# A change to a kernel

A Trainium2 kernel in raw Bass for eight cores. Each change is traced through the code before it is run; then its result is given, and at the end why.

## The inputs

From the reference program:

~~~python
D_MODEL = 1024
BATCH = 8
SEQ = 4096
DEPTH = 1
MIX_WIDTH = D_MODEL
ATT_HEAD_DIM = 64
ATT_HEADS = (MIX_WIDTH // 2) // ATT_HEAD_DIM
ATT_KV_HEADS = max(1, ATT_HEADS // 4)
ATT_GROUP = ATT_HEADS // ATT_KV_HEADS
ATT_SCALE = ATT_HEAD_DIM ** -0.5
WINDOW = 128
BLOCK = WINDOW
N_BUCKETS = 32
MAX_DISTANCE = 128
HG_DK = 128
HG_DV = 128
HG_HEADS = (MIX_WIDTH // 2) // HG_DV
CHUNK = 64
N_EXPERTS = 32
TOP_K = 4
D_FF = D_MODEL
SWIGLU_LIMIT = 7.0
SWIGLU_ALPHA = 1.702
EPS = 1e-5
ATT_Q = ATT_HEADS * ATT_HEAD_DIM
ATT_KV = ATT_KV_HEADS * ATT_HEAD_DIM
HG_K = HG_HEADS * HG_DK
HG_V = HG_HEADS * HG_DV
OUT_IN = ATT_Q + HG_V
IN_SIZES = (ATT_Q, ATT_KV, ATT_KV, HG_K, HG_K, HG_V, HG_V)
IN_COLS = sum(IN_SIZES)
IN_SPLITS = tuple(sum(IN_SIZES[:j + 1]) for j in range(len(IN_SIZES) - 1))
kernel_name = 'hymba_swa_sink_hgrn2_moe_adaln'
def setup_inputs(seed: int = 0) -> dict:
    key = jax.random.key(seed)
    ks = jax.random.split(key, 24)
    f32 = jnp.float32
    L = DEPTH
    def nrm(k, shape, scale):
        return scale * jax.random.normal(k, shape, f32)
    return {
        'x': nrm(ks[0], (BATCH, SEQ, D_MODEL), 1.0),
        'c': nrm(ks[1], (BATCH, D_MODEL), 1.0),
        'w_ada': nrm(ks[2], (L, D_MODEL, 6 * D_MODEL), 0.5 * D_MODEL ** -0.5),
        'b_ada': nrm(ks[3], (L, 6 * D_MODEL), 0.02),
        'g_mix': 1.0 + nrm(ks[4], (L, D_MODEL), 0.02),
        'w_in': nrm(ks[5], (L, D_MODEL, IN_COLS), D_MODEL ** -0.5),
        'b_in': nrm(ks[6], (L, IN_COLS), 0.02),
        'attn_sinks': nrm(ks[7], (L, ATT_HEADS), 0.5),
        'rel_bias': nrm(ks[8], (N_BUCKETS, ATT_HEADS), 0.5),
        'hg_lb': nrm(ks[9], (L + 1, HG_K), 1.0),
        'hg_norm_w': 1.0 + nrm(ks[10], (L, HG_DV), 0.02),
        'w_out': nrm(ks[11], (L, OUT_IN, D_MODEL), OUT_IN ** -0.5),
        'b_out': nrm(ks[12], (L, D_MODEL), 0.02),
        'g_ffn': 1.0 + nrm(ks[13], (L, D_MODEL), 0.02),
        'w_router': nrm(ks[14], (L, D_MODEL, N_EXPERTS), D_MODEL ** -0.5),
        'b_router': nrm(ks[15], (L, N_EXPERTS), 0.01),
        'w_gate_up': nrm(ks[16], (L, N_EXPERTS, D_MODEL, 2 * D_FF), D_MODEL ** -0.5),
        'b_gate_up': nrm(ks[17], (L, N_EXPERTS, 2 * D_FF), 0.02),
        'w_down': nrm(ks[18], (L, N_EXPERTS, D_FF, D_MODEL), D_FF ** -0.5),
        'b_down': nrm(ks[19], (L, N_EXPERTS, D_MODEL), 0.02),
        'g_final': 1.0 + nrm(ks[20], (D_MODEL,), 0.02),
    }
~~~

## The kernel

This version passes the check below. Parts that the changes do not touch are left out, as marked.

~~~python
import contextlib
import math
import numpy as np
import concourse.bass as bass
import concourse.mybir as mybir
from concourse.bass_utils import run_bass_kernel_spmd
F32 = mybir.dt.float32
BF16 = mybir.dt.bfloat16
AF = mybir.ActivationFunctionType
ALU = mybir.AluOpType
AX = mybir.AxisListType
D = 1024
NE = 32
EPS = 1e-5
ATT_SCALE = 64 ** -0.5
IN_COLS = 2816
NEG = -30000.0
PV_C, PV_GMIX, PV_GFFN, PV_BADA, PV_BIN, PV_BQ, PV_LB, PV_NW, PV_SINK, PV_BGU = 0, 8, 16, 24, 72, 94, 98, 106, 107, 111
NPV = PV_BGU + 512
TT = 256
STRIDE = 4096
NS = TT // 128
MAXT = 4 * 4096 // TT + NE // 2
I32 = mybir.dt.int32
# ... lines 25 to 27 left out
OP_NS = {"pe": 230, "act": 620, "dve": 700, "pool": 1270, "sp": 80}
LAT_NS = {"pe": 250, "act": 180, "dve": 120, "pool": 180, "sp": 0}
class Sched:
    STREAMS = ("pe", "act", "dve", "pool", "sp")
    def __init__(self):
        self.ops = {s: [] for s in self.STREAMS}
        self.last_write = {}
        self.readers = {}
        self.dma_counts = {}
        self.last_dma = {}
        self.recorded = []
    def add(self, stream, fn, r=(), w=(), dma=None, ns=None, lat=None, act_set=None):
        op = _Op()
        op.ns = ns if ns is not None else (950 if stream == "pool" and dma else OP_NS[stream])
        op.lat = lat if lat is not None else (4000 if dma else LAT_NS[stream])
        op.act_set, op.n = act_set, len(self.recorded)
        self.recorded.append(op)
        op.stream, op.fn, op.dma, op.sig, op.tok = stream, fn, dma is not None, False, None
        pr = [x for x in r if x.startswith("pb")]
        if pr:
            r = [x for x in r if not x.startswith("pb")]
            w = list(w) + pr
        deps = {}
        for x in r:
            d = self.last_write.get(x)
            if d is not None:
                deps[id(d)] = (d, True)
        for x in w:
            d = self.last_write.get(x)
            if d is not None and id(d) not in deps:
                deps[id(d)] = (d, False)
            for rd in self.readers.get(x, ()):
                if id(rd) not in deps:
                    deps[id(rd)] = (rd, False)
        op.deps = []
        op.after = [d for d, raw in deps.values()]
        op.chain = None
        if dma is not None:
            if dma in self.last_dma and id(self.last_dma[dma]) not in deps:
                op.chain = self.last_dma[dma]
            self.last_dma[dma] = op
        for d, raw in deps.values():
            if d.dma or d.stream != stream or op.dma:
                need = True
            else:
                need = stream != "pe"
            if need:
                op.deps.append(d)
                d.sig = True
        for x in r:
            self.readers.setdefault(x, []).append(op)
        for x in w:
            self.last_write[x] = op
            self.readers[x] = []
        if op.dma:
            c = self.dma_counts.get(dma, 0) + 16
            self.dma_counts[dma] = c
            op.tok = (("dma", dma), c)
        self.ops[stream].append(op)
        return op
    def hop(self, op, user):
        if user.chain is op or (user.stream == op.stream == "pe"):
            return 0
        return op.lat
    def links(self):
        before = [sorted({d.n for d in op.after} | ({op.chain.n} if op.chain is not None else set())) for op in self.recorded]
        users = [[] for _ in before]
        for i, ids in enumerate(before):
            for d in ids:
                users[d].append(i)
        return before, users
# ... lines 99 to 137 left out
    def order(self, rounds):
        ops = self.recorded
        before, users = self.links()
        def hop(i, u):
            return self.hop(ops[i], ops[u])
        path = [0] * len(ops)
        for i in range(len(ops) - 1, -1, -1):
            path[i] = ops[i].ns + max([hop(i, u) + path[u] for u in users[i]], default=0)
        best = None
        rank = [-x for x in path]
        for r in range(rounds):
            seq, end = self.place(before, users, hop, rank, True)
            if best is None or max(end) < best[0]:
                best = (max(end), seq)
            if r + 1 < rounds:
                _, back = self.place(users, before, lambda i, u: hop(u, i), [-x for x in end], False)
                rank = [-x for x in back]
        self.ops = {s: [ops[i] for i in best[1] if ops[i].stream == s] for s in self.STREAMS}
        return best[0]
    def emit(self, nc, es, tag):
        for s in self.STREAMS:
            c = 0
            for op in self.ops[s]:
                if not op.dma and op.sig:
                    c += 1
                    op.tok = (("eng", s), c)
        keys = [("eng", s) for s in self.STREAMS] + [("dma", k) for k in self.dma_counts]
        sems = {}
        for k in keys:
            sems[k] = es.enter_context(nc.semaphore("%s_%s_%s" % (tag, k[0], k[1])))
        with nc.Block() as block:
            sched = self
            def run_stream(s, eng):
                waited = {}
                for op in sched.ops[s]:
                    need = {}
                    for d in op.deps:
                        k, v = d.tok
                        if k[0] == "dma" and k[1].startswith("T:"):
                            v = sched.dma_counts[k[1]]
                        if need.get(k, 0) < v:
                            need[k] = v
                    for k, v in need.items():
                        if waited.get(k, 0) < v:
                            eng.wait_ge(sems[k], v)
                            waited[k] = v
                    ins = op.fn(eng)
                    if op.dma:
                        ins.then_inc(sems[op.tok[0]], 16)
                    elif op.sig:
                        ins.then_inc(sems[op.tok[0]], 1)
                if s == "sp":
                    for k, c in sched.dma_counts.items():
                        if waited.get(("dma", k), 0) < c:
                            eng.wait_ge(sems[("dma", k)], c)
            @block.tensor
            def _(e):
                run_stream("pe", e)
            @block.scalar
            def _(e):
                run_stream("act", e)
            @block.vector
            def _(e):
                run_stream("dve", e)
            @block.gpsimd
            def _(e):
                run_stream("pool", e)
            @block.sync
            def _(e):
                run_stream("sp", e)
def moe(nc, keep, WG0, WD0, gt2bc, AB, pv, identb, cnt, pad, w_gu, w_dn, hs, ys):
    with contextlib.ExitStack() as es:
        def sb(name, shape, dt=F32):
            return es.enter_context(nc.sbuf_tensor(name, list(shape), dt))
        def sem(name):
            return keep.enter_context(nc.semaphore("m_" + name))
        NW = 3
        WG = [WG0]
        WD = [WD0]
        for i in range(1, NW):
            WG.append(sb("WG%d" % i, [128, 8, 2 * D], BF16))
            WD.append(sb("WD%d" % i, [128, 8, D], BF16))
        hrow = sb("hrow", [128, NS, D], BF16)
        hTm = sb("hTm", [128, 8, TT], BF16)
        aTm = sb("aTm", [128, 8, TT], BF16)
        GB = sb("GB", [128, 2, TT])
        UB = sb("UB", [128, 3, TT])
        SB_ = sb("SB", [128, 2, TT])
        XB = sb("XB", [128, 2, TT])
        Y = sb("Y", [128, NS, D])
        ZT = sb("ZT", [128, D], BF16)
        PG = [es.enter_context(nc.psum_tensor("pg%d" % i, [128, 512], F32)) for i in range(2)]
        PT = [es.enter_context(nc.psum_tensor("pt%d" % i, [128, 4, TT], BF16)) for i in range(2)]
        PD = [es.enter_context(nc.psum_tensor("pd%d" % i, [128, 512], F32)) for i in range(2 * NS)]
        zr, hld, hfree, hTr, tr_, gur, guf, gr, sgr, dv, actr, dr, yr, yst, wf = [
            sem(n) for n in ("zr", "hld", "hfree", "hTr", "tr", "gur", "guf", "gr", "sgr", "dv", "actr", "dr", "yr", "yst", "wf")]
        wl, wd, fl = [[sem("%s%d" % (n, i)) for i in range(NW + 1)] for n in ("wl", "wd", "fl")]
        def take(e, s, n=1):
            e.wait_ge(s, n).then_inc(s, -n)
        def free(e, v):
            h = v.val
            if isinstance(h, bass.RegisterHandles):
                h = h.handles[0]
            e.free_register(h)
        def each_tile(e, regs, ex, body):
            for reg, c in zip(regs, (NE + ex, 2 * NE + ex)):
                e.reg_load(reg, cnt[0:1, c:c + 1])
            with e.If_ne(regs[0], 0):
                with e.Fori(0, regs[0]) as i:
                    body(NS)
                free(e, i)
            e.end_ifs()
            with e.If_ne(regs[1], 0):
                body(1)
            e.end_ifs()
        def counts(e):
            return e.alloc_register("nfull"), e.alloc_register("nhalf")
        with nc.Block() as block:
            @block.sync
            def _(e):
                regs = counts(e)
                row = e.alloc_register("row")
                def load(ns):
                    w = ns * 128
                    take(e, hfree)
                    v = e.snap(row, min_val=0, max_val=NE * STRIDE - w)
                    e.dma_start(out=hrow[:, 0:ns, :], in_=hs[bass.DynSlice(v, w), :].rearrange("(s p) c -> p s c", p=128)).then_inc(hld, 16)
                    vc = e.get_value_cache()
                    free(e, vc.lookup(v * D))
                    free(e, vc.lookup(v * D * 2))
                    free(e, v)
                    e.reg_add(row, row, w)
                e.wait_ge(zr, 1)
                for ex in range(NE):
                    e.wait_ge(fl[ex % (NW + 1)], 16 * (ex // (NW + 1) + 1))
                    e.reg_mov(row, ex * STRIDE)
                    each_tile(e, regs, ex, load)
                take(e, hfree)
                e.dma_start(out=hrow[:, 0, :], in_=hs[0:128, :]).then_inc(hld, 16)
            def transposes(e):
                take(e, hld, 16)
                for sub in range(NS):
                    for kc in range(8):
                        ins = e.transpose(out=PT[kc // 4][:, kc % 4, sub * 128:(sub + 1) * 128], in_=hrow[:, sub, kc * 128:(kc + 1) * 128], identity=identb[:, :])
                ins.then_inc(tr_, 1)
            @block.tensor
            def _(e):
                regs = counts(e)
                e.wait_ge(zr, 1)
                transposes(e)
                for ex in range(NE):
                    W, WDs = WG[ex % NW], WD[ex % NW]
                    def body(ns):
                        w = ns * 128
                        take(e, hTr)
                        for c in range(8):
                            take(e, guf)
                            for gu in range(2):
                                for kc in range(8):
                                    ins = e.matmul(PG[c % 2][:, gu * w:(gu + 1) * w], lhsT=W[:, kc, c * 256 + gu:c * 256 + 256:2], rhs=hTm[:, kc, 0:w],
                                                   start=(kc == 0), stop=(kc == 7))
                            ins.then_inc(gur, 1)
                        transposes(e)
                        for kc in range(8):
                            take(e, actr)
                            for sub in range(ns):
                                for dh in range(2):
                                    ins = e.matmul(PD[sub * 2 + dh][:, :], lhsT=aTm[:, kc, sub * 128:(sub + 1) * 128],
                                                   rhs=WDs[:, kc, dh * 512:(dh + 1) * 512], start=(kc == 0), stop=(kc == 7))
                        ins.then_inc(dr, 1)
                    loads = ex // NW + (1 if ex % NW else 0)
                    if loads:
                        e.wait_ge(wl[ex % NW], 64 * loads)
                        e.wait_ge(wd[ex % NW], 32 * loads)
                    each_tile(e, regs, ex, body)
            def evict_T(e):
                take(e, tr_)
                for kc in range(8):
                    ins = e.activation(out=hTm[:, kc, :], in_=PT[kc // 4][:, kc % 4, :], func=AF.Identity,
                                       scale=AB[:, 16 + kc:17 + kc], bias=AB[:, 24 + kc:25 + kc])
                ins.then_inc(hTr, 1)
                e.sem_inc(hfree, 1)
            @block.scalar
            def _(e):
                regs = counts(e)
                row = e.alloc_register("yrow")
                e.reg_mov(row, 0)
                e.sem_inc(hfree, 1)
                evict_T(e)
                def body(ns):
                    w = ns * 128
                    for c in range(8):
                        take(e, gr)
                        e.activation(out=SB_[:, c % 2, 0:w], in_=GB[:, c % 2, 0:w], func=AF.Sigmoid, scale=1.702).then_inc(sgr, 1)
                    evict_T(e)
                    take(e, yr)
                    v = e.snap(row, min_val=0, max_val=MAXT * TT - w)
                    e.dma_start(out=ys[bass.DynSlice(v, w), :].rearrange("(s p) c -> p s c", p=128), in_=Y[:, 0:ns, :]).then_inc(yst, 16)
                    vc = e.get_value_cache()
                    free(e, vc.lookup(v * D))
                    free(e, vc.lookup(v * D * 4))
                    free(e, v)
                    e.reg_add(row, row, w)
                for ex in range(NE):
                    each_tile(e, regs, ex, body)
                e.wait_ge(yst, 16)
            @block.vector
            def _(e):
                regs = counts(e)
                e.sem_inc(guf, 2)
                e.sem_inc(yst, 16)
                for ex in range(NE):
                    def body(ns):
                        w = ns * 128
                        def mul_sig(c):
                            take(e, sgr)
                            e.tensor_tensor(out=XB[:, c % 2, 0:w], in0=GB[:, c % 2, 0:w], in1=SB_[:, c % 2, 0:w], op=ALU.mult).then_inc(dv, 1)
                        def act_out(c):
                            take(e, dv)
                            e.scalar_tensor_tensor(out=aTm[:, c, 0:w], in0=UB[:, c % 3, 0:w], scalar=8.0, in1=XB[:, c % 2, 0:w],
                                                   op0=ALU.min, op1=ALU.mult).then_inc(actr, 1)
                        for c in range(8):
                            bc = PV_BGU + ex * 16 + c * 2
                            if c >= 2:
                                act_out(c - 2)
                            take(e, gur)
                            e.tensor_scalar(GB[:, c % 2, 0:w], PG[c % 2][:, 0:w], pv[:, bc:bc + 1], 7.0, op0=ALU.add, op1=ALU.min).then_inc(gr, 1)
                            e.tensor_scalar(UB[:, c % 3, 0:w], PG[c % 2][:, w:2 * w], pv[:, bc + 1:bc + 2], -6.0, op0=ALU.add, op1=ALU.max).then_inc(guf, 1)
                            if c >= 1:
                                mul_sig(c - 1)
                        mul_sig(7)
                        act_out(6)
                        act_out(7)
                        take(e, yst, 16)
                        take(e, dr)
                        for sub in range(ns):
                            for dh in range(2):
                                ins = e.tensor_tensor(out=Y[:, sub, dh * 512:(dh + 1) * 512], in0=PD[sub * 2 + dh][:, :],
                                                      in1=gt2bc[:, dh * 512:(dh + 1) * 512], op=ALU.mult)
                        ins.then_inc(yr, 1)
                    each_tile(e, regs, ex, body)
                    e.sem_inc(wf, 1)
            @block.gpsimd
            def _(e):
                def load_w(ex):
                    b = ex % NW
                    for q in range(4):
                        e.dma_start(out=WG[b][:, 2 * q:2 * q + 2, :],
                                    in_=w_gu[ex, q * 256:(q + 1) * 256, :].rearrange("(k p) n -> p k n", p=128)).then_inc(wl[b], 16)
                    for q in range(2):
                        e.dma_start(out=WD[b][:, 4 * q:4 * q + 4, :],
                                    in_=w_dn[ex, q * 512:(q + 1) * 512, :].rearrange("(k p) n -> p k n", p=128)).then_inc(wd[b], 16)
                e.memset(hrow[:, 1, :], 0.0)
                e.memset(ZT[:, :], 0.0).then_inc(zr, 1)
                def fill(ex):
                    e.indirect_dma_start(out=hs, out_offset=bass.IndirectOffsetOnAxis(ap=pad[:, ex:ex + 1], axis=0),
                                         in_=ZT[:, :], in_offset=None).then_inc(fl[ex % (NW + 1)], 16)
                e.wait_ge(zr, 1)
                fill(0)
                for ex in range(NE):
                    if ex >= NW:
                        e.wait_ge(wf, ex - NW + 1)
                    if ex:
                        load_w(ex)
                    if ex + 1 < NE:
                        fill(ex + 1)
def final(nc, keep, acc, ys, gfin, b_dn, cst, gt2bc, comb, W4a, IDa, POSa, adj, iota_e, out, SEQ):
    S = Sched()
    NB = 5
    NG = 5
    NT = SEQ // 128
    with contextlib.ExitStack() as es:
        def sb(name, shape, dt=F32):
            return es.enter_context(nc.sbuf_tensor(name, list(shape), dt))
        XF = sb("XF", [128, NB, D])
        G = sb("G", [128, NG * 4, D])
        OF = sb("OF", [128, 2, D])
        SQ = sb("SQf", [128, D], BF16)
        gfbc = sb("gfbc", [128, D])
        st = sb("st", [128, 3 * NB])
        OH = sb("OHf", [128, 4 * (NT - 1), NE])
        PF = sb("PF", [128, NT, 4])
        PI = sb("PI", [128, NT, 4], I32)
        bdn = sb("bdn", [32, D])
        idf = sb("idf", [128, 128])
        CT = sb("CTf", [32, 2, 128])
        PC = [es.enter_context(nc.psum_tensor("pc%d" % i, [128, 512], F32)) for i in range(2)]
        PF2 = [es.enter_context(nc.psum_tensor("pf%d" % i, [128, 512], F32)) for i in range(4)]
        S.add("sp", lambda e: e.dma_start(out=bdn[:, :], in_=b_dn), w=["bdn"], dma="bdn")
        S.add("sp", lambda e: e.dma_start(out=idf[:, :], in_=cst[:, 0:128]), w=["idf"], dma="idf")
        S.add("sp", lambda e: e.dma_start(out=gfbc[:, :], in_=gfin.partition_broadcast(128)), w=["gf"], dma="gf")
        def rows_of(t0, t1):
            n4 = 4 * (t1 - t0)
            oh = OH[:, 0:n4, :]
            ida, pf, pi, pos = [a[:, t0:t1, :].rearrange("p t k -> p (t k)") for a in (IDa, PF, PI, POSa)]
            pin = ["PI%d" % t for t in range(t0, t1)]
            S.add("dve", lambda e: e.tensor_tensor(out=oh, in0=iota_e.unsqueeze(1).to_broadcast([128, n4, NE]),
                                                   in1=ida.unsqueeze(2).to_broadcast([128, n4, NE]), op=ALU.is_equal), w=["OH"])
            S.add("dve", lambda e: e.tensor_tensor(out=oh, in0=oh, in1=adj[:, :].unsqueeze(1).to_broadcast([128, n4, NE]), op=ALU.mult),
                  r=["OH"], w=["OH"])
            S.add("dve", lambda e: e.tensor_reduce(out=pf, in_=oh, axis=AX.X, op=ALU.add), r=["OH"], w=["PF"])
            S.add("dve", lambda e: e.tensor_tensor(out=pi, in0=pf, in1=pos, op=ALU.add), r=["PF"], w=pin)
        def load(t):
            b = t % NB
            S.add("sp", lambda e: e.dma_start(out=XF[:, b, :], in_=acc[t * 128:(t + 1) * 128, :]), w=["X%d" % b], dma="x%d" % b)
        def gather(t):
            for k in range(4):
                gk = (t % NG) * 4 + k
                S.add("pool", lambda e, k=k, gk=gk: e.indirect_dma_start(out=G[:, gk, :], out_offset=None, in_=ys,
                                                                         in_offset=bass.IndirectOffsetOnAxis(ap=PI[:, t, k:k + 1], axis=0)),
                      r=["PI%d" % t], w=["G%d" % gk], dma="g%d" % gk)
        def bias(t):
            p = t % 2
            S.add("pe", lambda e: e.transpose(out=PC[p][0:32, 0:128], in_=comb[:, t, :], identity=idf[:, :]), r=["idf"], w=["pbc%d" % p])
            S.add("act", lambda e: e.copy(out=CT[:, p, :], in_=PC[p][0:32, 0:128]), r=["pbc%d" % p], w=["CT%d" % p])
            for dh in range(2):
                q = 2 * p + dh
                S.add("pe", lambda e, dh=dh, q=q: e.matmul(PF2[q][:, :], lhsT=CT[:, p, :], rhs=bdn[:, dh * 512:(dh + 1) * 512], start=True, stop=True),
                      r=["CT%d" % p, "bdn"], w=["pbf%d" % q])
        def combine(t):
# ... lines 458 to 463 left out
            for k in range(4):
                gk = (t % NG) * 4 + k
                S.add("dve", lambda e, k=k, gk=gk: e.scalar_tensor_tensor(out=XF[:, b, :], in0=G[:, gk, :], scalar=W4a[:, t, k:k + 1],
                                                                          in1=XF[:, b, :], op0=ALU.mult, op1=ALU.add),
                      r=["G%d" % gk, "X%d" % b], w=["X%d" % b])
            S.add("act", lambda e: e.activation(out=SQ[:, :], in_=XF[:, b, :], func=AF.Square, accum_out=ss), r=["X%d" % b], w=["SQ", "ss%d" % b])
            S.add("act", lambda e: e.activation(out=rs, in_=ss, func=AF.Ln, scale=1.0 / D, bias=EPS), r=["ss%d" % b], w=["rs%d" % b])
            S.add("act", lambda e: e.activation(out=rstd, in_=rs, func=AF.Exp, scale=-0.5), r=["rs%d" % b], w=["rt%d" % b])
        def finish(t):
            b, o = t % NB, t % 2
            rstd = st[:, 3 * b + 2:3 * b + 3]
            S.add("dve", lambda e: e.scalar_tensor_tensor(out=OF[:, o, :], in0=XF[:, b, :], scalar=rstd, in1=gfbc[:, :], op0=ALU.mult, op1=ALU.mult),
                  r=["X%d" % b, "rt%d" % b, "gf"], w=["O%d" % o])
            S.add("act", lambda e: e.dma_start(out=out[t * 128:(t + 1) * 128, :], in_=OF[:, o, :]), r=["O%d" % o], w=["out%d" % t], dma="o%d" % o)
        rows_of(0, 1)
        rows_of(1, NT)
        S.add("dve", lambda e: e.tensor_tensor(out=bdn[:, :], in0=bdn[:, :], in1=gt2bc[0:32, :], op=ALU.mult), r=["bdn"], w=["bdn"])
        for t in range(min(NB, NT)):
            load(t)
        for t in range(min(NG, NT)):
            gather(t)
        bias(0)
        for t in range(NT):
            if t + 1 < NT:
                bias(t + 1)
            combine(t)
            if t + NG < NT:
                gather(t + NG)
            if t >= 1:
                finish(t - 1)
                if t - 1 + NB < NT:
                    load(t - 1 + NB)
        finish(NT - 1)
        S.emit(nc, keep, "f")
def build(SEQ=4096):
    nc = bass.Bass("TRN2", target_bir_lowering=False)
    NGRP = SEQ // 1024
    def din(name, shape):
        return nc.dram_tensor(name, list(shape), F32, kind="ExternalInput").ap()
# ... lines 503 to 515 left out
    brt = din("brt", [1, NE])
    w_gu = din("w_gu", [NE, D, 2 * D])
    w_dn = din("w_dn", [NE, D, D])
    b_dn = din("b_dn", [NE, D])
    gfin = din("gfin", [1, D])
    out = nc.dram_tensor("out", [SEQ, D], F32, kind="ExternalOutput").ap()
    scr = nc.dram_tensor("scr", [8, 2, 256], F32, kind="Internal").ap()
    hs = nc.dram_tensor("hs", [NE * STRIDE, D], BF16, kind="Internal").ap()
    ys = nc.dram_tensor("ys", [MAXT * TT, D], F32, kind="Internal").ap()
    acc = nc.dram_tensor("acc", [SEQ, D], F32, kind="Internal").ap()
    S = Sched()
    lane_stack = []
    def A(stream, fn, r=(), w=(), dma=None, **kw):
        if lane_stack:
            lane_stack[-1].append((stream, fn, tuple(r), tuple(w), dma, kw))
        else:
            S.add(stream, fn, r=r, w=w, dma=dma, **kw)
    def record(*calls):
        lane_stack.append([])
        for f, *args in calls:
            f(*args)
        return lane_stack.pop()
    def weave(*lanes):
        lanes = [ln for ln in lanes if ln]
        pos = [0] * len(lanes)
        while True:
            live = [i for i in range(len(lanes)) if pos[i] < len(lanes[i])]
            if not live:
                break
            i = min(live, key=lambda j: pos[j] / len(lanes[j]))
            stream, fn, r, w, dm, kw = lanes[i][pos[i]]
            A(stream, fn, r=r, w=w, dma=dm, **kw)
            pos[i] += 1
    with contextlib.ExitStack() as keep, contextlib.ExitStack() as es:
        def sbk(name, shape, dt=F32):
            return keep.enter_context(nc.sbuf_tensor(name, list(shape), dt))
        def sb(name, shape, dt=F32):
            return es.enter_context(nc.sbuf_tensor(name, list(shape), dt))
        def psum(name, shape, dt=F32):
            return es.enter_context(nc.psum_tensor(name, list(shape), dt))
        NTOK = SEQ // 128
        NSL = SEQ // 512
        gt2bc = sbk("gt2bc", [128, D])
        pv = sbk("pv", [128, NPV])
        identb = sbk("identb", [128, 128], BF16)
        cnt = sbk("cnt", [1, 3 * NE], I32)
        W4a = sbk("W4a", [128, NTOK, 4])
        IDa = sbk("IDa", [128, NTOK, 4])
        POSa = sbk("POSa", [128, NTOK, 4])
        cst2t = sbk("cst2t", [128, 256])
        adj = sbk("adj", [128, NE])
        AB = sbk("AB", [128, 32])
        comb = sbk("comb", [128, NTOK, NE])
        pad = sbk("pad", [128, NE], I32)
        WG0 = sbk("WG0", [128, 8, 2 * D], BF16)
        WD0 = sbk("WD0", [128, 8, D], BF16)
        flat = WG0[:, :, :].rearrange("p a b -> p (a b)")
        HG = flat[:, 0:12288].bitcast(F32).rearrange("p (a b) -> p a b", b=512)
# ... lines 574 to 579 left out
        RING = 4
        Wd = sb("Wd", [128, 8, D], BF16)
        G2 = sb("G2", [128, 9, 512])
        AT = sb("AT", [128, 2, 512])
        den = sb("den", [128, 2, 256])
        PTb = sb("PTb", [128, 4, 512], BF16)
        BS = sb("BS", [128, 7, 512], BF16)
        XSb = sb("XSb", [128, 4, 512], BF16)
        E = sb("E", [128, 2, 8, 128])
# ... lines 589 to 609 left out
        KDT = sb("KDT", [128, 4, 128], BF16)
        state = sb("state", [128, 4, 128])
        ST = sb("ST", [128, 7, 128])
        statebf = sb("statebf", [128, 4, 128], BF16)
        SBF = sb("SBF", [128, 7, 128], BF16)
# ... lines 615 to 617 left out
        PB = [psum("pb%d" % i, [128, 512]) for i in range(7)]
        PBh = psum("pbh", [128, 1024], BF16)
        N0, N1, S0, AV, G0, G1, R0 = range(7)
        def pbn(i):
            return "pb%d" % i
        lbd, lb, oml, esink = sm[:, 8:12], sm[:, 12:16], sm[:, 16:20], sm[:, 20:24]
        def rings(n):
            c = [0]
            def nxt():
                c[0] += 1
                return (c[0] - 1) % n
            return nxt
# ... lines 630 to 633 left out
        def dma(eng, out_, in_, r=(), w=(), key=None, **kw):
            A(eng, lambda e: e.dma_start(out=out_, in_=in_), r=r, w=w, dma=key, **kw)
        def v3(ap, c=4):
            return ap.rearrange("p (c q) -> p c q", c=c)
        def lowp(fn):
            def g(e):
                with nc.allow_low_precision("sum of masked terms with one non-zero, or small integers"):
                    return fn(e)
            return g
        def hg(i):
            return HG[:, i, :]
        def g2(i):
            return G2[:, i, :]
        HGN = ["hg%d" % i for i in range(12)]
# ... lines 648 to 687 left out
        HIN = ["hiA0", "hiA1"]
# ... lines 689 to 767 left out
        def stats(xt, xres, junk, jres, col, tag):
            c0 = sm[:, col:col + 1]
            A("act", lambda e: e.activation(out=junk, in_=xt, func=AF.Square, accum_out=c0), r=xres, w=jres + ["ss" + tag], ns=1250)
            A("act", lambda e: e.activation(out=c0, in_=c0, func=AF.Ln, scale=1.0 / D, bias=EPS), r=["ss" + tag], w=["ss" + tag], ns=200, act_set="ex")
            A("act", lambda e: e.activation(out=c0, in_=c0, func=AF.Exp, scale=-0.5), r=["ss" + tag], w=["ss" + tag], ns=200, act_set="ex")
            return c0
        def load_w(blk):
            k = w_next()
            dma("pool", ring[:, k, :, :], w_in[:, blk * 256:(blk + 1) * 256].rearrange("(kc p) n -> p kc n", p=128), w=["ring%d" % k], key="ring%d" % k, lat=6000)
            return k
        def fm(k, c0, pb):
            for kc in range(8):
                A("pe", lambda e, kc=kc: e.matmul(PB[pb][:, :], lhsT=ring[:, k, kc, c0:c0 + 128], rhs=hT[:, kc, :], start=(kc == 0), stop=(kc == 7)),
                  r=["ring%d" % k] + ["hT%d" % t for t in range(2)], w=[pbn(pb)])
        def nbank():
            return (N0, N1)[nb_next()]
        def gbank():
            return (G0, G1)[gb_next()]
# ... lines 786 to 904 left out
        def halves(ap, BL):
            q = ap.rearrange("p (n j) -> p n j", j=BL)
            return q[:, :, BL // 2:BL], q[:, :, 0:BL // 2]
        def hgrn(s, h):
            p = s % 2
            slot = h
            QF, GS, SG = hg(slot), hg(4 + slot), hg(8 + slot)
# ... lines 912 to 1026 left out
        OH, OW, RK = rt[:, 64:192], rt[:, 192:320], rt[:, 320:352]
        I8, POSI = iu[:, 0:8], iu[:, 8:12]
        iota_e, ebase = cst2t[:, 128:160], cst2t[:, 160:192]
        def ke(ap):
            return ap.rearrange("p (k e) -> p k e", k=4)
        def ek(ap):
            return ap.rearrange("p (k e) -> p e k", k=4)
        def overk(ap):
            return ap.unsqueeze(1).to_broadcast([128, 4, NE])
        def overe(ap):
            return ap.unsqueeze(2).to_broadcast([128, 4, NE])
        def router(t):
# ... lines 1039 to 1070 left out
            A("dve", lambda e: e.tensor_copy(out=POSI, in_=POS), r=["POS"], w=["POSI"], ns=250)
            A("dve", lambda e: e.reduce_sum(out=SMC, in_=EX, axis=AX.X), r=["EX"], w=["SMC"], ns=150)
            A("dve", lambda e: e.reciprocal(out=SMC, in_=SMC), r=["SMC"], w=["SMC"], ns=160)
            A("dve", lambda e: e.tensor_scalar(W4, EX, SMC, None, op0=ALU.mult), r=["EX", "SMC"], w=["W4"], ns=230)
            A("dve", lambda e: e.tensor_tensor(out=ke(OW), in0=ke(OH), in1=overe(W4), op=ALU.mult), r=["OH", "W4"], w=["OW"], ns=330)
            A("dve", lambda e: e.tensor_reduce(out=cb, in_=ek(OW), axis=AX.X, op=ALU.add), r=["OW"], w=[cbn], ns=370)
            for k in range(4):
                A("pool", lambda e, k=k: e.indirect_dma_start(
                    out=hs, out_offset=bass.IndirectOffsetOnAxis(ap=POSI[:, k:k + 1], axis=0), in_=hx[:, b, :], in_offset=None),
                  r=[hxn, "POSI"], w=["hs_%d_%d" % (t, k)], dma="hx%d" % b, ns=1150)
        def routers(s):
            for i in range(4):
                router(s * 4 + i)
        def zeros(s):
            nz = (MAXT - 4 * SEQ // TT) // (NSL - 4)
            for j in range(4 * SEQ // TT + (s - 2) * nz, 4 * SEQ // TT + (s - 1) * nz):
                for q in range(NS):
                    dma("sp", ys[j * TT + q * 128:j * TT + (q + 1) * 128, :].rearrange("p (a c) -> p a c", c=128),
                        zt[:, :].unsqueeze(1).to_broadcast([128, 8, 128]), r=["zt", "kTm%d" % (s % 2)], key="zy%d" % s)
        def heads(s):
            for h in range(4):
                hgrn(s, h)
# ... lines 1093 to 1096 left out
        for s in range(NSL):
            lane_i = [(inproj, s, 1), (attention, s)]
            if s + 1 < NSL:
                lane_i += [(norm_in, s + 1), (qkv, s + 1), (inproj, s + 1, 0)]
            lane_r = [(zeros, s)] if 2 <= s < NSL - 2 else []
            if s > 0:
                lane_r += [(routers, s - 1)]
# ... lines 1104 to 1106 left out
        for q in range(4):
            dma("pool", WG0[:, 2 * q:2 * q + 2, :], w_gu[0, q * 256:(q + 1) * 256, :].rearrange("(k p) n -> p k n", p=128),
                w=HGN[4 * q:4 * q + 4] if q < 3 else ["hT0", "hT1"], key="wg%d" % q)
        for q in range(2):
            dma("pool", WD0[:, 4 * q:4 * q + 4, :], w_dn[0, q * 512:(q + 1) * 512, :].rearrange("(k p) n -> p k n", p=128),
                w=["ring%d" % (2 * q), "ring%d" % (2 * q + 1)], key="wd%d" % q)
        A("pe", lambda e: e.matmul(PB[R0][:, 0:NE], lhsT=onesb[:, :], rhs=selb[:, 1, :], start=True, stop=True), r=["onesb", "selsum"], w=[pbn(R0)])
        CN, NB, NH, NT, CU, P0, P1 = [x1[:, 1, j * NE:(j + 1) * NE] for j in range(7)]
        prow, spare = cst2t[:, 224:225], x1[:, 1, 7 * NE:7 * NE + 1]
        q3 = x1[:, 0, :].rearrange("p (e j) -> p e j", j=32)
        A("dve", lambda e: e.tensor_copy(out=CN, in_=PB[R0][:, 0:NE]), r=[pbn(R0)], w=["x1_1"])
        A("dve", lambda e: e.tensor_tensor(out=q3, in0=CN.unsqueeze(2).to_broadcast([128, NE, 32]),
                                           in1=cst2t[:, 192:224].unsqueeze(1).to_broadcast([128, NE, 32]), op=ALU.is_gt),
          r=["x1_1", "cst2"], w=["x1_0"])
        A("dve", lambda e: e.tensor_reduce(out=NT, in_=q3, axis=AX.X, op=ALU.add), r=["x1_0"], w=["x1_1"])
        A("dve", lambda e: e.tensor_reduce(out=NB, in_=q3[:, :, 1:32:2], axis=AX.X, op=ALU.add), r=["x1_0"], w=["x1_1"])
        A("dve", lambda e: e.scalar_tensor_tensor(out=NH, in0=NB, scalar=-2.0, in1=NT, op0=ALU.mult, op1=ALU.add), r=["x1_1"], w=["x1_1"])
        A("dve", lambda e: e.tensor_copy(out=cnt[:, :], in_=x1[0:1, 1, 0:3 * NE]), r=["x1_1"], w=["cnt"])
        A("dve", lambda e: e.tensor_tensor_scan(out=CU, data0=onesf[:, 0:NE], data1=NT, initial=0.0, op0=ALU.mult, op1=ALU.add),
          r=["x1_1", "onesf"], w=["x1_1"])
        A("dve", lambda e: e.tensor_tensor(out=CU, in0=CU, in1=NT, op=ALU.subtract), r=["x1_1"], w=["x1_1"])
        A("dve", lambda e: e.scalar_tensor_tensor(out=adj[:, :], in0=CU, scalar=128.0, in1=ebase, op0=ALU.mult, op1=ALU.subtract),
          r=["x1_1", "cst2"], w=["adj"])
        A("dve", lambda e: e.tensor_scalar(P1, CN, 4096.0, 4096.0, op0=ALU.is_lt, op1=ALU.mult), r=["x1_1"], w=["x1_1"])
        A("dve", lambda e: e.scalar_tensor_tensor(out=P1, in0=P1, scalar=-1.0, in1=ebase, op0=ALU.add, op1=ALU.add), r=["x1_1", "cst2"], w=["x1_1"])
        A("dve", lambda e: e.tensor_reduce(out=spare, in_=P1, axis=AX.X, op=ALU.max), r=["x1_1"], w=["x1_1"])
        A("dve", lambda e: e.tensor_scalar(P0, CN, prow, None, op0=ALU.add), r=["x1_1", "cst2"], w=["x1_1"])
        A("dve", lambda e: e.tensor_scalar(P1, P0, 4096.0, None, op0=ALU.is_lt), r=["x1_1"], w=["x1_1"])
        A("dve", lambda e: e.tensor_tensor(out=P0, in0=P0, in1=ebase, op=ALU.add), r=["x1_1", "cst2"], w=["x1_1"])
        A("dve", lambda e: e.tensor_scalar(P0, P0, spare, None, op0=ALU.subtract), r=["x1_1"], w=["x1_1"])
        A("dve", lambda e: e.tensor_tensor(out=P0, in0=P0, in1=P1, op=ALU.mult), r=["x1_1"], w=["x1_1"])
        A("dve", lambda e: e.tensor_scalar(pad[:, :], P0, spare, None, op0=ALU.add), r=["x1_1"], w=["pad"])
        S.order(12)
        S.emit(nc, keep, "a")
        es.close()
        moe(nc, keep, WG0, WD0, gt2bc, AB, pv, identb, cnt, pad, w_gu, w_dn, hs, ys)
        final(nc, keep, acc, ys, gfin, b_dn, cst, gt2bc, comb, W4a, IDa, POSa, adj, iota_e, out, SEQ)
    return nc
def _t5_bucket(dist):
    n = np.maximum(dist, 0)
    nf = np.maximum(n, 1).astype(np.float32)
    large = 16 + (np.log(nf / np.float32(16)) / np.float32(math.log(128 / 16)) * np.float32(16)).astype(np.int32)
    large = np.minimum(large, 31)
    return np.where(n < 16, n, large)
def _static_tables():
    oh = np.zeros((32, 2, 255), np.float32)
    neg = np.zeros((8, 2, 255), np.float32)
    for u in range(255):
        if u <= 127:
            oh[_t5_bucket(np.array(u)), 1, u] = 1.0
            neg[:, 0, u] = NEG
        else:
            oh[_t5_bucket(np.array(u - 127)), 0, u] = 1.0
            neg[:, 1, u] = NEG
    cst = np.zeros((128, 768), np.float32)
# ... lines 1162 to 1173 left out
    cst2[:, 192:224] = 128 * np.arange(32, dtype=np.float32)
    oh, neg = np.roll(oh, 127, axis=2), np.roll(neg, 127, axis=2)
    return oh.reshape(32, 510), neg.reshape(8, 510), cst, cst2
def _pack_pvec(b, c, g_mix, b_ada, b_in, g_ffn, hg_lb, hg_norm_w, attn_sinks, b_gate_up):
    pvv = np.zeros((128, NPV), np.float32)
# ... lines 1179 to 1190 left out
    pvv[64:128, PV_SINK:PV_SINK + 4] = attn_sinks[0][None, 4:8]
    pvv[:, PV_BGU:PV_BGU + 512] = b_gate_up[0].reshape(32, 8, 128, 2).transpose(2, 0, 1, 3).reshape(128, 512)
    return pvv
_NC_CACHE = {}
def run(inputs, SEQ=4096, cores=8):
    f = lambda a: np.ascontiguousarray(np.asarray(a, dtype=np.float32))
    x = f(inputs["x"])
    oh, neg, cst, cst2 = _static_tables()
    b_in = f(inputs["b_in"])
    rowsin = np.zeros((2, D), np.float32)
# ... lines 1201 to 1207 left out
    shared = dict(
        w_ada=f(inputs["w_ada"])[0], w_in=w_in, bada=f(inputs["b_ada"]), rowsin=rowsin, relb=f(inputs["rel_bias"]), ohb=oh, negb=neg, cst=cst, cst2=cst2,
        w_out=f(inputs["w_out"])[0], w_router=f(inputs["w_router"])[0], brt=f(inputs["b_router"]).reshape(1, NE),
        w_gu=f(inputs["w_gate_up"])[0], w_dn=f(inputs["w_down"])[0], b_dn=f(inputs["b_down"])[0], gfin=f(inputs["g_final"]).reshape(1, D))
    in_maps = []
    for b in range(cores):
# ... lines 1214 to 1222 left out
def kernel(**inputs):
    res = run(inputs, SEQ=4096, cores=8)
    return np.stack([np.asarray(r["out"], dtype=np.float32) for r in res.results], axis=0)
~~~

## The check

Each version is built for the chip and then run in the instruction-level simulator with its race detector on. The run must end, and the outputs must be finite and agree with the reference within bounds. A version can fail by a data race, a semaphore race, a deadlock, NaN or inf, wrong values, a read of memory that it has not written, or a refusal by the build. The simulator fills memory that was never written with NaN and refuses most reads of bytes that still belong to an earlier tile.

## Change 1, to the kernel above

~~~diff
--- before.py
+++ after.py
@@ -205,7 +205,7 @@
             @block.sync
             def _(e):
                 run_stream("sp", e)
-def moe(nc, keep, WG0, WD0, gt2bc, AB, pv, identb, cnt, pad, w_gu, w_dn, hs, ys):
+def moe(nc, keep, WG0, WD0, gt2bc, AB, pv, identb, cnt, pad, IDa, POSa, adj, iota_e, w_gu, w_dn, hs, ys):
     with contextlib.ExitStack() as es:
         def sb(name, shape, dt=F32):
             return es.enter_context(nc.sbuf_tensor(name, list(shape), dt))
@@ -224,13 +224,18 @@
         UB = sb("UB", [128, 3, TT])
         SB_ = sb("SB", [128, 2, TT])
         XB = sb("XB", [128, 2, TT])
+        XH = sb("XH", [128, 8, 128])
+        UH = sb("UH", [128, 8, 128])
+        GH, SH = [sb(n, [128, 4, 128]) for n in ("GH", "SH")]
+        OH = sb("OHm", [128, 32, NE])
+        PF = sb("PFm", [128, 32])
         Y = sb("Y", [128, NS, D])
         ZT = sb("ZT", [128, D], BF16)
         PG = [es.enter_context(nc.psum_tensor("pg%d" % i, [128, 512], F32)) for i in range(2)]
         PT = [es.enter_context(nc.psum_tensor("pt%d" % i, [128, 4, TT], BF16)) for i in range(2)]
         PD = [es.enter_context(nc.psum_tensor("pd%d" % i, [128, 512], F32)) for i in range(2 * NS)]
-        zr, hld, hfree, hTr, tr_, gur, guf, gr, sgr, dv, actr, dr, yr, yst, wf = [
-            sem(n) for n in ("zr", "hld", "hfree", "hTr", "tr", "gur", "guf", "gr", "sgr", "dv", "actr", "dr", "yr", "yst", "wf")]
+        zr, hld, hfree, hTr, tr_, gur, guf, gr, sgr, dv, actr, dr, yr, yst, wf, sgh, dvh, rw = [
+            sem(n) for n in ("zr", "hld", "hfree", "hTr", "tr", "gur", "guf", "gr", "sgr", "dv", "actr", "dr", "yr", "yst", "wf", "sgh", "dvh", "rw")]
         wl, wd, fl = [[sem("%s%d" % (n, i)) for i in range(NW + 1)] for n in ("wl", "wd", "fl")]
         def take(e, s, n=1):
             e.wait_ge(s, n).then_inc(s, -n)
@@ -328,7 +333,10 @@
                     w = ns * 128
                     for c in range(8):
                         take(e, gr)
-                        e.activation(out=SB_[:, c % 2, 0:w], in_=GB[:, c % 2, 0:w], func=AF.Sigmoid, scale=1.702).then_inc(sgr, 1)
+                        if ns == 1:
+                            e.activation(out=SH[:, c % 4, :], in_=GH[:, c % 4, :], func=AF.Sigmoid, scale=1.702).then_inc(sgh, 1)
+                        else:
+                            e.activation(out=SB_[:, c % 2, 0:w], in_=GB[:, c % 2, 0:w], func=AF.Sigmoid, scale=1.702).then_inc(sgr, 1)
                     evict_T(e)
                     take(e, yr)
                     v = e.snap(row, min_val=0, max_val=MAXT * TT - w)
@@ -346,6 +354,19 @@
                 regs = counts(e)
                 e.sem_inc(guf, 2)
                 e.sem_inc(yst, 16)
+                done = 0
+                for t0 in range(0, POSa.shape[1], 8):
+                    ida, pos = [x[:, t0:t0 + 8, :].rearrange("p t k -> p (t k)") for x in (IDa, POSa)]
+                    e.wait_ge(rw, done)
+                    e.tensor_tensor(out=OH[:, :, :], in0=iota_e.unsqueeze(1).to_broadcast([128, 32, NE]),
+                                    in1=ida.unsqueeze(2).to_broadcast([128, 32, NE]), op=ALU.is_equal).then_inc(rw, 1)
+                    e.wait_ge(rw, done + 1)
+                    e.tensor_tensor(out=OH[:, :, :], in0=OH[:, :, :], in1=adj[:, :].unsqueeze(1).to_broadcast([128, 32, NE]), op=ALU.mult).then_inc(rw, 1)
+                    e.wait_ge(rw, done + 2)
+                    e.tensor_reduce(out=PF[:, :], in_=OH[:, :, :], axis=AX.X, op=ALU.add).then_inc(rw, 1)
+                    e.wait_ge(rw, done + 3)
+                    e.tensor_tensor(out=pos.bitcast(I32), in0=PF[:, :], in1=pos, op=ALU.add).then_inc(rw, 1)
+                    done += 4
                 for ex in range(NE):
                     def body(ns):
                         w = ns * 128
@@ -356,18 +377,34 @@
                             take(e, dv)
                             e.scalar_tensor_tensor(out=aTm[:, c, 0:w], in0=UB[:, c % 3, 0:w], scalar=8.0, in1=XB[:, c % 2, 0:w],
                                                    op0=ALU.min, op1=ALU.mult).then_inc(actr, 1)
-                        for c in range(8):
-                            bc = PV_BGU + ex * 16 + c * 2
-                            if c >= 2:
-                                act_out(c - 2)
-                            take(e, gur)
-                            e.tensor_scalar(GB[:, c % 2, 0:w], PG[c % 2][:, 0:w], pv[:, bc:bc + 1], 7.0, op0=ALU.add, op1=ALU.min).then_inc(gr, 1)
-                            e.tensor_scalar(UB[:, c % 3, 0:w], PG[c % 2][:, w:2 * w], pv[:, bc + 1:bc + 2], -6.0, op0=ALU.add, op1=ALU.max).then_inc(guf, 1)
-                            if c >= 1:
-                                mul_sig(c - 1)
-                        mul_sig(7)
-                        act_out(6)
-                        act_out(7)
+                        def half_out(c):
+                            take(e, dvh)
+                            e.scalar_tensor_tensor(out=aTm[:, c, 0:w], in0=UH[:, c, :], scalar=8.0, in1=XH[:, c, :],
+                                                   op0=ALU.min, op1=ALU.mult).then_inc(actr, 1)
+                        if ns == 1:
+                            for c in range(8):
+                                bc = PV_BGU + ex * 16 + c * 2
+                                if c >= 3:
+                                    half_out(c - 3)
+                                take(e, gur)
+                                e.tensor_scalar(UH[:, c, :], PG[c % 2][:, w:2 * w], pv[:, bc + 1:bc + 2], -6.0, op0=ALU.add, op1=ALU.max)
+                                e.tensor_scalar(GH[:, c % 4, :], PG[c % 2][:, 0:w], pv[:, bc:bc + 1], 7.0, op0=ALU.add, op1=ALU.min).then_inc(gr, 1)
+                                e.sem_inc(guf, 1)
+                            for c in range(5, 8):
+                                half_out(c)
+                        else:
+                            for c in range(8):
+                                bc = PV_BGU + ex * 16 + c * 2
+                                if c >= 2:
+                                    act_out(c - 2)
+                                take(e, gur)
+                                e.tensor_scalar(GB[:, c % 2, 0:w], PG[c % 2][:, 0:w], pv[:, bc:bc + 1], 7.0, op0=ALU.add, op1=ALU.min).then_inc(gr, 1)
+                                e.tensor_scalar(UB[:, c % 3, 0:w], PG[c % 2][:, w:2 * w], pv[:, bc + 1:bc + 2], -6.0, op0=ALU.add, op1=ALU.max).then_inc(guf, 1)
+                                if c >= 1:
+                                    mul_sig(c - 1)
+                            mul_sig(7)
+                            act_out(6)
+                            act_out(7)
                         take(e, yst, 16)
                         take(e, dr)
                         for sub in range(ns):
@@ -389,6 +426,14 @@
                                     in_=w_dn[ex, q * 512:(q + 1) * 512, :].rearrange("(k p) n -> p k n", p=128)).then_inc(wd[b], 16)
                 e.memset(hrow[:, 1, :], 0.0)
                 e.memset(ZT[:, :], 0.0).then_inc(zr, 1)
+                nh = e.alloc_register("nhalf")
+                def halves_of(ex):
+                    e.reg_load(nh, cnt[0:1, 2 * NE + ex:2 * NE + ex + 1])
+                    with e.If_ne(nh, 0):
+                        for c in range(8):
+                            take(e, sgh)
+                            e.tensor_tensor(out=XH[:, c, :], in0=GH[:, c % 4, :], in1=SH[:, c % 4, :], op=ALU.mult).then_inc(dvh, 1)
+                    e.end_ifs()
                 def fill(ex):
                     e.indirect_dma_start(out=hs, out_offset=bass.IndirectOffsetOnAxis(ap=pad[:, ex:ex + 1], axis=0),
                                          in_=ZT[:, :], in_offset=None).then_inc(fl[ex % (NW + 1)], 16)
@@ -401,6 +446,10 @@
                         load_w(ex)
                     if ex + 1 < NE:
                         fill(ex + 1)
+                    if ex >= NW - 1:
+                        halves_of(ex - NW + 1)
+                for ex in range(NE - NW + 1, NE):
+                    halves_of(ex)
 def final(nc, keep, acc, ys, gfin, b_dn, cst, gt2bc, comb, W4a, IDa, POSa, adj, iota_e, out, SEQ):
     S = Sched()
     NB = 5
@@ -415,9 +464,7 @@
         SQ = sb("SQf", [128, D], BF16)
         gfbc = sb("gfbc", [128, D])
         st = sb("st", [128, 3 * NB])
-        OH = sb("OHf", [128, 4 * (NT - 1), NE])
-        PF = sb("PF", [128, NT, 4])
-        PI = sb("PI", [128, NT, 4], I32)
+        PI = POSa[:, :, :].bitcast(I32)
         bdn = sb("bdn", [32, D])
         idf = sb("idf", [128, 128])
         CT = sb("CTf", [32, 2, 128])
@@ -426,17 +473,6 @@
         S.add("sp", lambda e: e.dma_start(out=bdn[:, :], in_=b_dn), w=["bdn"], dma="bdn")
         S.add("sp", lambda e: e.dma_start(out=idf[:, :], in_=cst[:, 0:128]), w=["idf"], dma="idf")
         S.add("sp", lambda e: e.dma_start(out=gfbc[:, :], in_=gfin.partition_broadcast(128)), w=["gf"], dma="gf")
-        def rows_of(t0, t1):
-            n4 = 4 * (t1 - t0)
-            oh = OH[:, 0:n4, :]
-            ida, pf, pi, pos = [a[:, t0:t1, :].rearrange("p t k -> p (t k)") for a in (IDa, PF, PI, POSa)]
-            pin = ["PI%d" % t for t in range(t0, t1)]
-            S.add("dve", lambda e: e.tensor_tensor(out=oh, in0=iota_e.unsqueeze(1).to_broadcast([128, n4, NE]),
-                                                   in1=ida.unsqueeze(2).to_broadcast([128, n4, NE]), op=ALU.is_equal), w=["OH"])
-            S.add("dve", lambda e: e.tensor_tensor(out=oh, in0=oh, in1=adj[:, :].unsqueeze(1).to_broadcast([128, n4, NE]), op=ALU.mult),
-                  r=["OH"], w=["OH"])
-            S.add("dve", lambda e: e.tensor_reduce(out=pf, in_=oh, axis=AX.X, op=ALU.add), r=["OH"], w=["PF"])
-            S.add("dve", lambda e: e.tensor_tensor(out=pi, in0=pf, in1=pos, op=ALU.add), r=["PF"], w=pin)
         def load(t):
             b = t % NB
             S.add("sp", lambda e: e.dma_start(out=XF[:, b, :], in_=acc[t * 128:(t + 1) * 128, :]), w=["X%d" % b], dma="x%d" % b)
@@ -445,7 +481,7 @@
                 gk = (t % NG) * 4 + k
                 S.add("pool", lambda e, k=k, gk=gk: e.indirect_dma_start(out=G[:, gk, :], out_offset=None, in_=ys,
                                                                          in_offset=bass.IndirectOffsetOnAxis(ap=PI[:, t, k:k + 1], axis=0)),
-                      r=["PI%d" % t], w=["G%d" % gk], dma="g%d" % gk)
+                      w=["G%d" % gk], dma="g%d" % gk)
         def bias(t):
             p = t % 2
             S.add("pe", lambda e: e.transpose(out=PC[p][0:32, 0:128], in_=comb[:, t, :], identity=idf[:, :]), r=["idf"], w=["pbc%d" % p])
@@ -475,8 +511,6 @@
             S.add("dve", lambda e: e.scalar_tensor_tensor(out=OF[:, o, :], in0=XF[:, b, :], scalar=rstd, in1=gfbc[:, :], op0=ALU.mult, op1=ALU.mult),
                   r=["X%d" % b, "rt%d" % b, "gf"], w=["O%d" % o])
             S.add("act", lambda e: e.dma_start(out=out[t * 128:(t + 1) * 128, :], in_=OF[:, o, :]), r=["O%d" % o], w=["out%d" % t], dma="o%d" % o)
-        rows_of(0, 1)
-        rows_of(1, NT)
         S.add("dve", lambda e: e.tensor_tensor(out=bdn[:, :], in0=bdn[:, :], in1=gt2bc[0:32, :], op=ALU.mult), r=["bdn"], w=["bdn"])
         for t in range(min(NB, NT)):
             load(t)
@@ -1139,7 +1173,7 @@
         S.order(12)
         S.emit(nc, keep, "a")
         es.close()
-        moe(nc, keep, WG0, WD0, gt2bc, AB, pv, identb, cnt, pad, w_gu, w_dn, hs, ys)
+        moe(nc, keep, WG0, WD0, gt2bc, AB, pv, identb, cnt, pad, IDa, POSa, adj, iota_e, w_gu, w_dn, hs, ys)
         final(nc, keep, acc, ys, gfin, b_dn, cst, gt2bc, comb, W4a, IDa, POSa, adj, iota_e, out, SEQ)
     return nc
 def _t5_bucket(dist):
~~~

### Trace

**Step 1. The diff, hunk by hunk.**
- `moe` signature gains `IDa, POSa, adj, iota_e`; the call in `build` matches.
- New SBUF tensors `XH`, `UH` [128,8,128], `GH`, `SH` [128,4,128], `OH` [128,32,32], `PF` [128,32], all fp32; new semaphores `sgh`, `dvh`, `rw`.
- Scalar body: for `ns == 1` the sigmoid reads `GH[c%4]`, writes `SH[c%4]`, increments `sgh`.
- Vector prologue: four rounds turn `POSa` in place into int32 rows, chained by `rw`.
- Vector body: the `ns == 1` path writes `UH[c]` and `GH[c%4]`, issues `e.sem_inc(guf, 1)`, and runs `half_out` on `dvh`; the `ns == 2` path is only indented.
- GpSimd: `halves_of` writes `XH[c] = GH*SH` after `sgh`; called for `ex - 2` in the loop and for 30, 31 after it.
- `final`: `OH`, `PF`, `PI`, `rows_of` removed; `PI` is a bitcast of `POSa`; the gather loses `r=["PI%d"]`.

**Step 2. SBUF space in `moe`, bytes per partition.**
- Kept tensors: gt2bc 4096, pv 623×4 = 2492, identb 256, cnt 384, W4a/IDa/POSa 1536, cst2t 1024, adj 128, AB 128, comb 4096, pad 128, WG0 32768, WD0 16384: 63,420.
- Old `moe` tensors: WG 65,536, WD 32,768, hrow 4096, hTm 4096, aTm 4096, GB 2048, UB 3072, SB 2048, XB 2048, Y 8192, ZT 2048: 130,048.
- New: 4096 + 4096 + 2048 + 2048 + 4096 + 128 = 16,512.
- Total 209,980. The Trainium skill, page "SBUF — State Buffer", gives about 208 KiB usable. Margin about 2,900 bytes, enough for padding on about 30 tensors. Further kept tensors in left-out lines of `build` cannot be counted. On the printed lines it fits.

**Step 3. The `rw` prologue.** `POSa.shape[1]` = 32, so t0 = 0, 8, 16, 24 and each view is 8×4 = 32 columns, matching `OH` and `PF`. Round 0 waits 0, 1, 2, 3; round 3 waits 12 to 15. Only the vector engine increments `rw`, each increment rides on its instruction, and the next waits for it. The overwrite of `OH` in round 1 waits `rw >= 4`, past the reduce that read it. `adj`, `IDa` and `POSa` come from the earlier block (`router` partly left out). The in-place fp32-to-int32 write covers exactly its input. This closes.

**Step 4. `final` reading `PI`.** The removed `rows_of` carried waits on `OH`, `PF` and `PI%d`; only the gather consumed the last. The bytes are now written in the `moe` block, a block earlier, and the last of them is followed by many consumed vector increments before `final` begins. No reader is left without a writer.

**Step 5. Is there a deadlock from GpSimd's order?** At loop trip ex, GpSimd waits `wf >= ex-2` (experts up to ex-3 done on vector), loads, issues `fill(ex+1)`, then `halves_of(ex-2)`.
- ex = 2: `halves_of(0)` needs expert 0's half tile. That needs `WG0`, and `fl` for expert 0 and, for the `transposes` inside the body, expert 1's load: `fill(1)` was issued at ex = 0.
- ex = 3: `wf >= 1` needs expert 0 finished, which `halves_of(0)` allowed.
- If experts 1 to 3 were empty, the next tile load would wait on `fill(4)`, issued only at ex = 3. However `halves_of(0)` needs only `sgh`, and the eight gate chunks precede `transposes(e)` in the tensor body. With 16,384 assignments over 32 experts, empty runs are unlikely too.
- Tail: ex = 31 runs `halves_of(29)`, then 30 and 31. All 32 are covered once.
- Counts per half tile: `gr` 8/8, `sgh` 8/8, `dvh` 8/8 (c−3 gives 0..4, then 5..7), `actr` 8/8, `guf` 8/8. No cycle appears.

**Step 6. Reuse of `GH`, `SH`, `UH`, `XH`.**
- Vector writes `GH[0]` again at c = 4. `half_out(0)` at c = 3 took `dvh` from the product that read `GH[0]` and `SH[0]`, so both the sigmoid and the product are complete.
- Scalar writes `SH[0]` at c = 4 after `gr` number 5, which follows that same `dvh`.
- `UH[c]` is written with no increment, and `half_out(c)` reads it. The chain is UH write, GH write with `gr`, sigmoid with `sgh`, product with `dvh`; the GH write sits between them on the same queue.
- `XH[c]` and `UH[c]` of the next half tile follow `actr`, `dr` and a later `gur`.
- Operands are legal: GpSimd touches SBUF only; each `tensor_scalar` has one PSUM input.
These places hold.

**Step 7. What releases `PG[c % 2]` in a half tile?** The full path has `...op1=ALU.max).then_inc(guf, 1)` on the last instruction that reads the bank. The new path has:
`e.tensor_scalar(UH[:, c, :], PG[c % 2][:, w:2 * w], ...)` with no increment,
`e.tensor_scalar(GH[:, c % 4, :], PG[c % 2][:, 0:w], ...).then_inc(gr, 1)`,
`e.sem_inc(guf, 1)`.
By hand, with `guf` = 2 at tile start: tensor takes it for c = 0 (bank pg0) and c = 1 (pg1), leaving 0, and stops at `take(e, guf)` for c = 2, whose matmul writes `PG[0][:, 0:128]` with `start=True`. Vector takes `gur`, issues both reads of `PG[0]`, then the `sem_inc`.
The Trainium skill, page "PSUM — Partial Sum Buffer", states that semaphore operations are sequencer-only, that the sequencer waits only for dispatch of earlier instructions, and that a trailing increment is not a completion signal. So `guf` can reach 1 while both reads of `PG[0]` are in flight.
Does another wait close it? Between `take(e, guf)` and the matmul the tensor stream has none. `gr` fires on completion but goes to the scalar engine, and no wait that tensor passes before the matmul for chunk c carries that chain for chunk c − 2, the last one read from the same bank. The write for c = 2 is therefore unordered with the read of the same columns 0:128 for c = 0; the same holds for c = 3 to 7.

**Step 8. Comparison with the existing `e.sem_inc(hfree, 1)` and `e.sem_inc(wf, 1)`.** Those release `hrow` and the weights, whose readers are tensor instructions already confirmed complete through `tr_` and `dr` before the increment. The new `sem_inc` releases memory read by its own engine's unfinished instructions, so the passing pattern gives no cover.

**Step 9. Is the path reached?** `body(1)` runs when `NH` = NT − 2·NB is nonzero, that is when an expert has an odd count of 128-row blocks. With 32 experts on each of eight cores and counts scattered around 512, such experts are all but certain.

**Step 10. Weighing.** Space fits narrowly, counts balance, no cycle was found. The one fault shown by the printed lines is step 7: at the first half tile, the matmul into `PG[0]` for c = 2 has no completion edge from the vector reads for c = 0, on any schedule. Wrong values would follow only later, and a refusal for space rests on unseen lines. The forecast is a data race on PSUM `pg0`.

Verdict before the run: it fails with a data race (chance of passing: 10 in 100).

### Result

The version failed with a data race.

~~~text
PsumBankConflict: PSUM bank conflict (core 0): PE WRITE(pg0) and the earlier DVE READ(pg0) both use PSUM bank 0, partitions 0-31, and nothing orders them: the earlier instruction is DVE instruction #1964 and engine PE is only synchronized with DVE instructions through #1958.
Prior Instruction I-32273 : DVE TensorScalarPtr out=[dt.float32@GH_set:[[512, 128], [1, 128]]] in=[dt.float32@pg0_set:[[512, 128], [1, 128]], dt.float32@pv_set+143:[[623, 128], [1, 1]], 7] op0=AluOpType.add reverse0=False op1=AluOpType.min reverse1=False apply_transpose=False is_tensor_scalar_addr=False is_scalar_tensor_tensor=False is_tensor_tensor_scan=False negate_second_output=False  update:S[m_gr]++1
Current Instruction I-17612 :  PE Matmult out=[dt.float32@pg0_set:[[512, 128], [1, 128]]] in=[dt.bfloat16@hTm_set:[[2048, 128], [1, 128]], dt.bfloat16@WG2_set+512:[[16384, 128], [2, 128]]] start_tensor_calc=True stop_tensor_calc=False tile_size=(128, 128) tile_position=(0, 0) 
~~~

## Trying a fix

Step 7 found this fault. The unordered DVE instruction #1964 is the `GH` read of `pg0`; PE is synchronized only through #1958. A repair must release `guf` after `gr` proves both reads complete; this one keeps `UH` before `GH` for `half_out`.

~~~diff
--- before.py
+++ after.py
@@ -335,4 +335,5 @@
                         take(e, gr)
                         if ns == 1:
+                            e.sem_inc(guf, 1)
                             e.activation(out=SH[:, c % 4, :], in_=GH[:, c % 4, :], func=AF.Sigmoid, scale=1.702).then_inc(sgh, 1)
                         else:
@@ -390,5 +391,4 @@
                                 e.tensor_scalar(UH[:, c, :], PG[c % 2][:, w:2 * w], pv[:, bc + 1:bc + 2], -6.0, op0=ALU.add, op1=ALU.max)
                                 e.tensor_scalar(GH[:, c % 4, :], PG[c % 2][:, 0:w], pv[:, bc:bc + 1], 7.0, op0=ALU.add, op1=ALU.min).then_inc(gr, 1)
-                                e.sem_inc(guf, 1)
                             for c in range(5, 8):
                                 half_out(c)
~~~

The scalar engine reaches `sem_inc` only after `take(e, gr)`, which follows completion of both reads, and the tensor engine then takes `guf`. Eight releases per half tile remain. The new risk is two engines incrementing `guf`; `gr` orders vector before scalar, and `sgh` then `dvh` order scalar before the next vector increments. A fault hidden in the GpSimd or `final` lines remains possible, but none is visible. Chance of passing: 85 in 100.

The patched version passed the check.

The run confirms the patched version under the check (not run on a chip), with no semaphore race found. It cures the release; cover of the `UH` read by the `gr` count rests on vector completing in order. "A repair must release `guf` after `gr`" is too strong: an increment completing behind both reads would serve. Given up: a half tile's `guf` release now also waits for the scalar stream to reach its `take(e, gr)`. The `fill(4)` cycle over empty experts is left.

## Why change 1 failed

`e.sem_inc(guf, 1)` in the `ns == 1` path released `PG[c % 2]` without riding on a reader of the bank. By the Trainium skill, page "PSUM — Partial Sum Buffer", the increment belongs on the engine instruction itself, because it then fires on completion, or on a drain where a standalone one is needed. Before the change `guf` rode on the last reader of the bank.

A chip is exposed too (not run): by that page, an overlap in one bank and quadrant raises `PSUM_COLLISION` and corrupts reads.

The trace in hindsight. Step 7 decided it by the right cause and named the reported pair of bank accesses.

Step 5 says `halves_of(0)` needs "expert 1's load"; it needs only `sgh`, since the eight gate chunks precede `transposes(e)`, as the step's third bullet states. That bullet clears only `halves_of(0)`: if expert 0 has a tile and experts 1 to 3 have none, `wf >= 1` at ex = 3 still needs `dr`, which follows the `transposes(e)` that wait for `fill(4)`, and `fill(4)` comes after that wait. "No cycle appears" therefore holds only while such empty runs do not occur; the kernel before the change and the patched version have the same cycle.

Step 2's sums hold (63,420 + 130,048 + 16,512 = 209,980), and its doubt over left-out tensors is settled: the kernel built. Step 3 rested partly on the left-out `router`. Step 9's guess that a half tile occurs is confirmed.

To carry over. When a change moves the release of a buffer, here a PSUM bank, from `.then_inc` to a bare `sem_inc`, check whether the engine may still have accesses to it in flight. A bare increment is safe where an earlier wait or an explicit drain has already confirmed every such access complete (a wait, with `hfree` and `wf`); otherwise the increment must ride on an engine instruction that completes behind them all, or on a drain.
